# A change to a kernel

A Trainium2 kernel in Tile. Each change is traced through the code before it is run; then its result is given, and at the end why.

## The inputs

From the reference program:

~~~python
D_MODEL = 2048
BATCH = 1
SEQ = 256
DEPTH = 1
DEC_BATCH = 8
DEC_SEQ = 4
PAST_LEN = 2048
PAGE_SIZE = 128
HEAD_DIM = 128
CONV_DIM = D_MODEL // 4
CONV_W = 3
NSA_WIDTH = D_MODEL // 2
NSA_HEADS = NSA_WIDTH // HEAD_DIM
NSA_KV = 2
NSA_HPG = NSA_HEADS // NSA_KV
KV_WIDTH = NSA_KV * HEAD_DIM
MEM_HEADS = 4
MEM_WIDTH = MEM_HEADS * HEAD_DIM
N_MEM = 256
MIX_WIDTH = CONV_DIM + NSA_WIDTH + MEM_WIDTH
ROPE_DIM = HEAD_DIM // 4
ROPE_THETA = 500000.0
CMP_BLOCK = 64
SEL_BLOCK = 64
TOP_N = 16
WINDOW = 512
Q_BLOCK = 128
N_BRANCH = 3
N_KV_PARTS = 4
NORM_EPS = 1e-6
MASK_NEG = -1e30
FORCE = 1e9
ATTN_SCALE = HEAD_DIM ** -0.5
IN_SPLITS = (CONV_DIM, CONV_DIM, CONV_DIM, CONV_DIM,
             NSA_WIDTH, NSA_WIDTH, NSA_HEADS * N_BRANCH,
             KV_WIDTH * 6,
             MEM_WIDTH, MEM_WIDTH)
IN_WIDTH = sum(IN_SPLITS)
kernel_name = 'hymba_conv_nsa_mem_decode_step'
_drawn_inputs = setup_inputs
def setup_inputs(seed: int = 0) -> dict:
    key = jax.random.key(seed)
    ks = jax.random.split(key, 18)
    f32 = jnp.float32
    n_pages = PAST_LEN // PAGE_SIZE
    n_pool = (DEC_BATCH * n_pages * 5) // 4
    w_buf = min(WINDOW, PAST_LEN)
    def nrm(k, shape, s=1.0):
        return jax.random.normal(k, shape, f32) * s
    perm = jax.random.permutation(ks[6], n_pool)
    return {
        'x_prompt': nrm(ks[0], (BATCH, SEQ, D_MODEL)),
        'x_sample': nrm(ks[1], (DEC_BATCH, DEC_SEQ, D_MODEL)),
        'cache_kv': nrm(ks[2], (DEPTH, n_pool, PAGE_SIZE, N_KV_PARTS, NSA_KV, HEAD_DIM)),
        'cache_win': nrm(ks[3], (DEPTH, DEC_BATCH, w_buf, 2, NSA_KV, HEAD_DIM)),
        'state_conv': nrm(ks[4], (DEPTH, DEC_BATCH, CONV_W - 1, CONV_DIM)),
        'cache_mem': nrm(ks[5], (DEPTH, DEC_BATCH, N_MEM, 2, MEM_HEADS, HEAD_DIM)),
        'page_table': perm[:DEC_BATCH * n_pages].reshape(DEC_BATCH, n_pages).astype(jnp.int32),
        'mem_prompt': nrm(ks[7], (BATCH, N_MEM, D_MODEL)),
        'norm_g': 1.0 + nrm(ks[8], (DEPTH, D_MODEL), 0.02),
        'w_in': nrm(ks[9], (DEPTH, D_MODEL, IN_WIDTH), D_MODEL ** -0.5),
        'w_conv': nrm(ks[10], (DEPTH, CONV_W, CONV_DIM), CONV_W ** -0.5),
        'a_cmp': nrm(ks[11], (DEPTH, 2, CMP_BLOCK, HEAD_DIM), CMP_BLOCK ** -0.5),
        'w_cmp': nrm(ks[12], (DEPTH, 2, HEAD_DIM, HEAD_DIM), HEAD_DIM ** -0.5),
        'mem_norm_g': 1.0 + nrm(ks[13], (DEPTH, D_MODEL), 0.02),
        'w_mem_kv': nrm(ks[14], (DEPTH, D_MODEL, 2 * MEM_WIDTH), D_MODEL ** -0.5),
        'w_out': nrm(ks[15], (DEPTH, MIX_WIDTH, D_MODEL), MIX_WIDTH ** -0.5),
        'final_g': 1.0 + nrm(ks[16], (D_MODEL,), 0.02),
    }
def setup_inputs(seed=0):
    import zlib
    import numpy as np
    out = dict(_drawn_inputs(seed))
    spreads = {}
    factors = {'mem_norm_g': 7.728, 'final_g': 8.449}
    for name, (base, spread) in spreads.items():
        noise = np.random.default_rng([zlib.crc32(name.encode()), seed]).standard_normal(out[name].shape)
        drawn = base * np.exp(spread * noise) if base else spread * noise
        out[name] = __import__('jax').numpy.asarray(drawn.astype(out[name].dtype))
    for name, factor in factors.items():
        out[name] = (out[name] * factor).astype(out[name].dtype)
    return out
~~~

## The kernel

This version passes the check below. Parts that the changes do not touch are left out, as marked.

~~~python
import numpy as np
from contextlib import ExitStack
import concourse.bass as bass
import concourse.tile as tile
from concourse import mybir
from concourse.bass import ds
from concourse._compat import with_exitstack
F32 = mybir.dt.float32
F32R = mybir.dt.float32r
I32 = mybir.dt.int32
AF = mybir.ActivationFunctionType
ALU = mybir.AluOpType
AX = mybir.AxisListType
PSUM = bass.MemoryType.PSUM
SP = mybir.EngineType.SP
D = 2048
KT = 16
NTP = 256
NTS = 32
NT = NTP + NTS
NPG = 128
SCALE = 128 ** -0.5
EPS = 1e-6
NEG = -1e30
_CONST = [
    ("ng", KT), ("eps", 1), ("ones", 1), ("row", 1),
    ("ident", 128), ("causal", 256), ("rep", 128), ("newmask", 64), ("winmask", 4),
    ("cmpadd", 8), ("cmp01", 8), ("memadd", 2), ("mg", 2), ("mh", 4), ("gsel", 24), ("esel", 8), ("brsel", 3), ("bsel", 4), ("hsel", 8),
    ("cos", NT), ("sin", NT), ("fg", KT), ("acmp", 128), ("wcmp", 256), ("wconv", 12), ("sconv", 64),
# ... lines 30 to 36 left out
CE = _COFF["ident"][0]
# ... lines 38 to 40 left out
C_SEL = C_NS + 32
CS = C_SEL + 2048
CMP_LAG = 2
WAIT, AHEAD = 0.8, -1.5
BACKLOG = 1.6
NST = 6
T_C0, T_C1, T_K0, T_V0 = (24, 94), (94, 185), (67, 113), (128, 162)
T_MK, T_K1, T_MV, T_V1 = (111, 117), (165, 204), (230, 240), (259, 271)
T_WIN = (20, 31)
T_LAST = 4
LAST_PASS = 272
DMA_PIECE, DMA_LAG = 1.75, 4.0
CMP_GAP = 1.75
ISSUE = {"cmp_load": 1.5, "selk_load": 3.75, "selv_load": 0.0}
EARLY = 154
XSQ_AT = (7, 8, 10, 12, 13)
X_AT = (16, 17)
ON_SYNC = 14
KV_ORDER = (2, 4, 3, 5, 0, 1)
WR, WH, WL = 5, 3, 2
LOAD_AT = 21
# ... lines 62 to 71 stand in the diff
    one = pool("one", 1)
    xhl = pool("xhl", 1)
    pw = pool("pw", 1)
    pzt = pool("pzt", 2)
    pbig = pool("pbig", 3)
    psm = pool("psm", 2)
    pz = pool("pz", 2, space=PSUM)
    pss = pool("pss", 2, space=PSUM)
    ptr = pool("ptr", 2, space=PSUM)
    pos = pool("pos", 1, space=PSUM)
    pop = pool("pop", 1, space=PSUM)
    ctx.enter_context(tc.manual_schedule())
    now = [0]
    live = []
    at = [6.0, 6.0, 6.0, 6.0, 6.0]
    VEC, ACT, SYNC = 2, 3, 4
    kind = [None]
    def size(x):
        n = 1
        for w in x.shape[1:]:
            n *= w
        return n
    def matmul(out, a, b, **kw):
        n = size(out)
        k, t = ((0, n / 2400 + 0.0115) if b.dtype == F32R else (1, n * 0.00048 + 0.008) if out.shape[0] == 32
                else (2, max(0.21, n * 0.00143)))
        if k != kind[0]:
            at[0] += 0.2 if 1 in (k, kind[0]) else 0.08
        kind[0] = k
        at[0] += t
        nc.tensor.matmul(out, a, b, **kw)
    def transpose(out, a, b):
        kind[0] = 2
        at[0] += 0.107
        nc.tensor.transpose(out, a, b)
    class Timed:
        def __init__(self, engine, i, fixed, each):
            self.engine, self.i, self.fixed, self.each = engine, i, fixed, each
        def __getattr__(self, name):
            def call(*args, **kw):
                n = max(size(x) for x in args if hasattr(x, "shape"))
# ... lines 113 to 115 left out
    vec, act = Timed(nc.vector, VEC, 0.03, 0.0011), Timed(nc.scalar, ACT, 0.16, 0.00083)
# ... lines 117 to 127 left out
    def spawn(gen, delay=0):
        live.append([now[0] + delay, gen])
    def chunk():
        now[0] += 1
        for item in list(live):
            if item[0] <= now[0]:
                d = next(item[1], None)
                if d is None:
                    live.remove(item)
                else:
                    item[0] = now[0] + d
    def idle():
        at[0] += 1.4
        chunk()
    def take(name):
        while name in env:
            yield 1
        env[name] = True
    def small(w, name, bufs=2):
        return psm.tile([128, w], F32, name=name, tag=name, bufs=bufs)
    def zt(tag, name=None):
        return pzt.tile([128, NT], F32, name=name or tag, tag=tag)
    c = one.tile([128, CW], F32, name="cst")
    ptt = one.tile([1, 256], I32, name="ptt")
    rows_v = one.tile([128, 32], I32, name="rows_v")
    def C(name):
# ... lines 154 to 163 stand in the diff
        vec.scalar_tensor_tensor(r, t, 1.5, r, op0=ALU.add, op1=ALU.mult)
# ... lines 165 to 171 stand in the diff
        if s < NH:
            raws[s] = pw.tile([128, 1024], F32, name=f"w{s}", tag="wr", bufs=WR)
            if s > 1:
                (nc.gpsimd if s >= ON_SYNC else nc.sync).dma_start(raws[s], wsrc[s])
            loading(DMA_PIECE)
    def w_hi(s):
        if DIRECT <= s < NH and s not in his:
            his[s] = pw.tile([128, 1024], F32R, name=f"wh{s}", tag="wh", bufs=WH)
            act.activation(his[s], raws[s], AF.Copy)
# ... lines 181 to 187 stand in the diff
        for i, (hi, lo) in enumerate(halves):
            while N == NT and env.get("x", 0) < min(8 * i + 8, KT):
                idle()
            product_half(ps[:, :N], hi, lo, i == 0, i == len(halves) - 1)
        return ps[:, :N]
    def product_half(out, hi, lo, first, last):
        s = nhalf[0]
        nhalf[0] += 1
        w_hi(s + 2)
        w_lo(s + 1)
        wh, wl = his.pop(s), los.pop(s)
        mm = []
        for j in range(8):
            a = wh[:, j * 128:(j + 1) * 128]
            mm += [(j, a, hi(j)), (j + (0 if s > DIRECT + 1 else 4), a, lo(j)), (j + 8, wl[:, j * 128:(j + 1) * 128], hi(j))]
        mm.sort(key=lambda x: x[0])
        for n, (_, a, b) in enumerate(mm):
            if s == DIRECT and n == 0:
                w_load(s + WR)
            if n == LOAD_AT:
                w_load(s + WR + 1)
                next(x_next, None)
            matmul(out, a, b, start=(first and n == 0), stop=(last and n == 23))
            if n == 23 and LOW_FIRST <= s < NH - 18:
                w_lo(s + 2)
            if n % 12 == 11 and not (last and n == 23):
                chunk()
    half_of = lambda hi, lo, k0, N: (lambda j: hi[:, k0 + j, :N], lambda j: lo[:, k0 + j, :N])
    def first_tiles():
        z = [pz.tile([128, 512], F32, name=f"zf{i}", tag="z")[:, :256] for i in range(2)]
        for k0 in (0, 8):
            for i in range(2):
                s = nhalf[0]
                nhalf[0] += 1
                w_hi(s + 2)
                w_lo(s + 1)
                w = raws[s]
                for j in range(8):
                    matmul(z[i], w[:, j * 128:(j + 1) * 128], m_g(k0 + j, 1)[:, 0], start=(k0 + j == 0), stop=(k0 + j == 15))
                    if j == 7:
                        w_load(s + WR)
                        first_loads(s)
                        if s == 1:
# ... lines 231 to 237 left out
                            w_hi(4)
                            for k in (8, 12):
                                m_square(k)
                    if j == 3 or j == 7 and k0 == 0:
                        chunk()
                if k0 == 8:
                    yield z[i]
    def proj(hi, lo, N):
        return product([half_of(hi, lo, k0, N) for k0 in (0, 8)], N)
    pooled = [one.tile([128, 2, 2, 8, 4, 4], F32, name=f"pooled{i}") for i in range(2)]
    acmp = C("acmp").rearrange("p (k j) -> p k j", k=2)
    mixed = one.tile([128, KT, NT], F32, name="mixed")
    mkT = mixed[:, 8:12, 0:256]
    mvn = lambda s, h: mixed[:, 12 + 2 * s + h // 2, (h % 2) * 128:(h % 2 + 1) * 128]
    wcmp = C("wcmp").rearrange("p (k e) -> p k e", k=2)
# ... lines 253 to 263 left out
    def page_ids(first, n):
        _, vs = nc.values_load_multi_w_load_instructions(
            ptt[0:1, first:first + n], engines=[SP], min_val=0, max_val=159,
            skip_runtime_bounds_check_because="page ids lie within the pool by the table's meaning")
        return vs
    def load_pages(t, src, first, n):
        w = 1024 // n
        for i, v in enumerate(page_ids(first, n)):
            nc.sync.dma_start(t[:, i * w:(i + 1) * w], src[ds(v, 1)].rearrange("a p c -> p (a c)"))
    def cmp_load(s, n, t):
        load_pages(t, ckc, s * 2, 2)
    unsummed = []
    def cmp_use(s, t):
        t = t[0]
        tm = t.rearrange("p (pg kv r j) -> p pg kv r j", pg=2, kv=2, j=64)
        done = []
        for kv, eng in ((0, vec), (1, nc.gpsimd)):
            done.append(eng.tensor_tensor(tm[:, :, kv], tm[:, :, kv],
                                          acmp[:, kv].unsqueeze(1).unsqueeze(1).to_broadcast([128, 2, 4, 64]), op=ALU.mult).ins)
        tc.add_manual_dep(done[1], done[0].name, mybir.DependencyInfo(mybir.DependencyClass.Sync, mybir.DependencyReason.DATA),
                          reason="GpSimd's half after VectorE's")
        cmp_sum()
        unsummed.append((s, t))
        spawn(cmp_last(s), CMP_LAG)
# ... lines 288 to 294 left out
    def cmp_sum():
        if not unsummed:
            return
        s, t = unsummed.pop()
        pp, b = (s % 32) // 4, s % 4
        pv = pooled[s // 32].rearrange("p k g q b n -> p (k g) q b n")[:, :, pp, b]
        vec.tensor_reduce(pv.rearrange("p a (c n) -> p c a n", n=2), t.rearrange("p (c a n j) -> p c a n j", c=2, a=4, j=64),
                                axis=AX.X, op=ALU.add)
        used_up(cmp_use, s)
        if s % 32 == 31:
            spawn(dec_cmp(s // 32))
    def dec_cmp(hf):
        yield from until(VEC)
        while ("S", hf) not in env or hf and "first" not in env:
            yield 1
        t = ptr.tile([128, 512], F32, name=f"kcT{hf}", tag="t")
# ... lines 311 to 314 left out
        t = ptr.tile([128, 512], F32, name=f"vc{hf}", tag="t")
        for g in range(2):
            matmul(t[:, g * 128:(g + 1) * 128], pooled[hf][:, 1, g].rearrange("p q b n -> p (q b n)"), wcmp[:, 1], start=True, stop=True)
        act.activation(Vc, t[:, :256], AF.Copy)
        yield from until(VEC)
        S = env["S", hf]
        s = pss.tile([128, 512], F32, name=f"sc{hf}", tag="s")
        for g in range(2):
            for b in range(4):
                matmul(s[32 * b:32 * b + 32, 0:32], qcols(1, 4 * hf + b, g), kcT[:, g].rearrange("p (q b n) -> p q b n", q=8, b=4)[:, :, b, :],
                                 start=(g == 0), stop=(g == 1), skip_group_check=True)
        mx, nm, sm = small(1, "mx1"), small(1, "nm1"), small(1, "sm1")
        vec.tensor_reduce(mx, s[:, 0:32], axis=AX.X, op=ALU.max)
# ... lines 328 to 330 left out
        act.activation(S[:, 0:32], s[:, 0:32], AF.Exp, scale=SCALE, bias=nm, accum_out=sm)
# ... lines 332 to 336 left out
        t = ptr.tile([128, 512], F32, name=f"imp{hf}", tag="t")
        matmul(t[:, 0:32], C("rep"), S[:, 0:32], start=True, stop=True)
        imp = small(32, "imp", 1)
        vec.tensor_copy(imp, t[:, 0:32])
        yield 1
        v8, v16 = small(8, "v8"), small(8, "v16")
        iv = imp[:, 1:31]
# ... lines 344 to 348 left out
        madd = small(32, "madd", 1)
        vec.tensor_scalar(madd, imp, -1.0, NEG, op0=ALU.is_ge, op1=ALU.mult)
# ... lines 351 to 353 left out
        spawn(dec_softmax(hf), 1)
    def scores(hf, o, t, keys):
        s = pss.tile([128, 512], F32, name=f"sk{hf}", tag="s")
        keys = [keys(x) for x in t]
        for c0 in range(2):
            for g in range(2):
                for b in range(4):
                    matmul(s[32 * b:32 * b + 32, c0 * 256:c0 * 256 + 256], qcols(0, 4 * hf + b, g), keys[2 * c0 + b // 2](b % 2, g),
                           start=(g == 0), stop=(g == 1), skip_group_check=True)
        act.activation(env["S", hf][:, o:o + 512], s, AF.Copy)
    def selk_load(j, n, t):
        load_pages(t, ckk, j * 16 + n * 4, 4)
    def selk_use(j, t):
        hf, pp = j // 4, j % 4
        if pp == 0:
            while hf and not env.get(("decoded", 0)):
                yield 1
            env["S", hf] = pbig.tile([128, CS], F32, name=f"S{hf}", tag="S", bufs=1)
# ... lines 372 to 377 left out
    def wink_load(j, n, t):
        nc.sync.dma_start(t, wk[2 * j + n // 2, n % 2])
    def wink_use(hf, t):
# ... lines 381 to 386 left out
        S = env["S", hf]
        s = pss.tile([128, 512], F32, name=f"sn{hf}", tag="s")
        for j in range(2):
            for g in range(2):
                for b in range(4):
                    matmul(s[32 * b:32 * b + 32, 32 * j:32 + 32 * j], qcols(0, 4 * hf + b, g),
                                     kk[:, 2 * j + g, 256:288], start=(g == 0), stop=(g == 1), skip_group_check=True)
        nmask = C("newmask")[:, hf * 32:(hf + 1) * 32]
        vec.tensor_tensor(S[:, C_NS:C_NS + 32], s[:, 0:32], nmask, op=ALU.add)
        vec.tensor_tensor(S[:, C_NW:C_NW + 32], s[:, 32:64], nmask, op=ALU.add)
        w = S[:, C_NW - 4:C_NW]
        behind(VEC, ACT)
        vec.tensor_tensor(w, w, C("winmask"), op=ALU.add)
# ... lines 400 to 402 left out
    def dec_softmax(hf):
        while not env.get(("keys", hf)):
            yield 1
        S = env["S", hf]
        mx = small(8, "mx8")
        for i in range(4):
            sel = S[:, C_SEL + i * 512:C_SEL + (i + 1) * 512].rearrange("p (n j) -> p n j", j=64)
            vec.tensor_tensor(sel, sel, env["madd", hf][:, i * 8:i * 8 + 8].unsqueeze(2).to_broadcast([128, 8, 64]), op=ALU.add)
            vec.tensor_reduce(mx[:, i:i + 1], sel, axis=AX.XY, op=ALU.max)
            yield 1
        vec.tensor_scalar(S[:, 0:32], S[:, 0:32], gs[:, hf, 0:1], None, op0=ALU.mult)
        vec.tensor_reduce(mx[:, 4:5], S[:, C_NS:C_SEL], axis=AX.X, op=ALU.max)
        vec.tensor_reduce(mx[:, 5:6], S[:, C_WIN:C_NS], axis=AX.X, op=ALU.max)
# ... lines 416 to 434 left out
        X = small(128, "odr", 1)
# ... lines 436 to 481 left out
        nc.gpsimd.indirect_dma_start(t, None, ckv, bass.IndirectOffsetOnAxis(ap=rows_v[:, j * 4 + b:j * 4 + b + 1], axis=0))
# ... lines 483 to 510 left out
    def memk_use(j, t):
# ... lines 512 to 516 left out
        for h, x in enumerate(t):
            tv = x.rearrange("p (c s) -> p c s", c=4)
            for c_ in range(4):
                matmul(s[32 * c_:32 * c_ + 32, j * 256:(j + 1) * 256], qmz[:, c_, j, h, :], tv[:, c_], start=(h == 0), stop=(h == 3),
                       skip_group_check=True)
# ... lines 522 to 532 left out
        vec.tensor_reduce(mx, Sv, axis=AX.X, op=ALU.max)
# ... lines 534 to 536 left out
        act.activation(Sv, Sv, AF.Exp, scale=SCALE, bias=nm, accum_out=sm)
# ... lines 538 to 541 left out
        act.activation(Sv, Sv, AF.Copy, scale=sm)
# ... lines 543 to 608 left out
    buffers = [one.tile([128, 1024], F32, name=f"st{i}") for i in range(NST)]
    free = []
# ... lines 611 to 654 left out
            raw = pbig.tile([128, 1024], F32, name=f"rx{k0}", tag="big")
# ... lines 656 to 690 left out
    for _ in range(WARM):
# ... lines 692 to 697 left out
    wbg = qmz.rearrange("p c b h n -> p (c b h n)")[:, 0:KT * 32].rearrange("p (k n) -> p k n", n=32)
# ... lines 699 to 709 left out
        vec.tensor_tensor(macc, macc, m_flat(k), op=ALU.add)
# ... lines 711 to 764 left out
    GROUPS = ((0, 0), (128, 0), (160, 96))
    def token_rstd(dst, planes, n, lag):
        groups = [x for x in GROUPS if x[0] + 128 <= n]
        ps = pss.tile([128, 512], F32, name="ssq", tag="s")
# ... lines 769 to 779 left out
    def spread_tokens(out, r, groups):
        for i, (_, c0) in enumerate(groups):
            n = 128 - c0
            matmul(out[:, i * 128:i * 128 + n], r[:, i:i + 1].to_broadcast([128, 128]), ident[:, c0:], start=True, stop=True)
# ... lines 784 to 801 left out
    def sum_x():
        quarters = small(32, "imp", 1)
# ... lines 804 to 860 left out
        vec.tensor_scalar(gates, gates, 0.5, 0.5, op0=ALU.mult, op1=ALU.add)
# ... lines 862 to 883 left out
        vec.tensor_tensor(t2, r, cos, op=ALU.mult)
        yield 1
        vec.tensor_tensor(t1, t1, sin, op=ALU.mult)
        vec.tensor_tensor(t2, t1, t2, op=ALU.add)
# ... lines 888 to 909 left out
        if part in (2, 4):
# ... lines 911 to 925 left out
        if part in (0, 1):
# ... lines 927 to 930 left out
        if part in (3, 5):
# ... lines 932 to 955 left out
        act.activation(e, z, AF.Tanh, scale=0.5)
        vec.scalar_tensor_tensor(e, e, 1.0, z, op0=ALU.add, op1=ALU.mult)
# ... lines 958 to 1012 left out
    def prompt_mem(tt):
        P = pbig.tile([128, 4, 256], F32, name=f"Pm{tt}", tag="big")
        mx, nm, sm = small(4, "mx4"), small(4, "nm4"), small(4, "sm4")
        for hp in range(2):
            s = pss.tile([128, 512], F32, name=f"sm{tt}{hp}", tag="s")
# ... lines 1018 to 1020 left out
            vec.tensor_reduce(mx[:, 2 * hp:2 * hp + 2], s.rearrange("p (h s) -> p h s", h=2), axis=AX.X, op=ALU.max)
# ... lines 1022 to 1024 left out
            for h in range(2):
                i = 2 * hp + h
                act.activation(P[:, i, :], s[:, h * 256:(h + 1) * 256], AF.Exp, scale=SCALE, bias=nm[:, i:i + 1],
                                     accum_out=sm[:, i:i + 1])
# ... lines 1029 to 1031 left out
        vec.tensor_tensor(P, P, sm.unsqueeze(2).to_broadcast([128, 4, 256]), op=ALU.mult)
        yield from until(VEC)
        PT = pbig.tile([128, 2, 512], F32, name=f"PTm{tt}", tag="big")
        for s in range(2):
            t = ptr.tile([128, 512], F32, name=f"ptm{tt}{s}", tag="t")
            for h in range(4):
                transpose(t[:, h * 128:(h + 1) * 128], P[:, h, s * 128:(s + 1) * 128], ident)
            act.activation(PT[:, s, :], t, AF.Copy)
            yield from until(ACT)
        o = pop.tile([128, 512], F32, name=f"om{tt}", tag="o")
# ... lines 1042 to 1045 left out
        act.activation(mixed[:, 4:8, tt * 128:(tt + 1) * 128], o.rearrange("p (h t) -> p h t", h=4), AF.Copy)
    def prompt_cmp():
        rows = pbig.tile([128, 1024], F32, name="vrows", tag="big")[:, :192].rearrange("p (g r h n) -> p g r h n", g=2, r=3, h=8)
        vec.memset(rows, 0.0)
        for g in range(2):
            vec.tensor_copy(rows[:, g, :, 4 * g:4 * g + 4, :],
                                  pool_p[:, 1, g].unsqueeze(1).unsqueeze(1).to_broadcast([128, 3, 4, 4]))
        yield from until(VEC)
        t = ptr.tile([128, 512], F32, name="kcps", tag="t")
        matmul(t[:, 0:8], wcmp[:, 0], pool_p[:, 0].rearrange("p g n -> p (g n)"), start=True, stop=True)
        for g in range(2):
            matmul(t[0:96, 128 + g * 128:256 + g * 128], rows[:, g].rearrange("p r h n -> p (r h n)"), wcmp[:, 1], start=True, stop=True)
# ... lines 1058 to 1060 left out
        act.activation(v, t[0:96, 128:384], AF.Copy)
        vec.tensor_tensor(v[32:64], t[32:64, 128:384], v[32:64].bitcast(F32), op=ALU.subtract)
        yield from until(VEC)
        s = pss.tile([128, 512], F32, name="scp", tag="s")
        for i in range(4):
            matmul(s[32 * i:32 * i + 32, :], kcp[:, i // 2, :], qq[:, 2 * i:2 * i + 2, :].rearrange("p h t -> p (h t)"), start=True,
                   stop=True, skip_group_check=True)
        sT = pbig.tile([128, 1024], F32, name="scpT", tag="big")
        act.activation(sT[:, :512], s, AF.Copy)
        yield from until(ACT)
        t = ptr.tile([128, 512], F32, name="scpt", tag="t")
        for i in range(4):
            transpose(t[:, i * 128:(i + 1) * 128], sT[:, i * 128:(i + 1) * 128], ident)
        add = C("cmpadd").rearrange("p (a n) -> p a n", a=2)
        m01 = C("cmp01").rearrange("p (a n) -> p a n", a=2)
        tv = t.rearrange("p (h a i n) -> p a i h n", h=2, a=2, i=4)
        for a in range(2):
            vec.tensor_tensor(pc[:, a].rearrange("p (i h) n -> p i h n", h=2), tv[:, a, :, :, 0:4],
                                    add[:, a].unsqueeze(1).unsqueeze(1).to_broadcast([128, 4, 2, 4]), op=ALU.add)
        mx, sm = small(16, "mxc", 1), small(16, "smc", 1)
        pcv = pc.rearrange("p a h n -> p (a h) n")
        bc = lambda x: x.unsqueeze(2).to_broadcast([128, 16, 4])
        vec.tensor_reduce(mx, pcv, axis=AX.X, op=ALU.max)
        vec.tensor_tensor(pcv, pcv, bc(mx), op=ALU.subtract)
        yield 1
        act.activation(pcv, pcv, AF.Exp, scale=SCALE)
        yield 1
        vec.tensor_reduce(sm, pcv, axis=AX.X, op=ALU.add)
# ... lines 1089 to 1091 left out
        vec.tensor_tensor(pc, pc, m01.unsqueeze(2).to_broadcast([128, 2, 8, 4]), op=ALU.mult)
        for a in range(2):
            vec.tensor_tensor(pc3[:, a], pc[:, a].unsqueeze(1).to_broadcast([128, 3, 8, 4]),
                                    smv[:, a].unsqueeze(1).unsqueeze(3).to_broadcast([128, 3, 8, 4]), op=ALU.mult)
        yield from until(VEC)
    def prompt_nsa(g, tt):
        L = 128 * (tt + 1)
        acc = pop.tile([128, 512], F32, name=f"acc{g}{tt}", tag="o")
        t = ptr.tile([128, 512], F32, name=f"pct{g}{tt}", tag="t")
        transpose(t[0:96, 0:128], pc3[:, tt].rearrange("p r h n -> p (r h n)"), ident)
        pcT = pbig.tile([128, 1024], F32R, name=f"pcT{g}{tt}", tag="big")
        parts, own = pcT[0:96, 512:640], pcT[0:96, 0:512]
        act.activation(parts, t[0:96, 0:128], AF.Copy)
        behind(VEC, ACT)
        vec.tensor_tensor(parts[64:96], t[64:96, 0:128], parts[64:96].bitcast(F32), op=ALU.subtract)
        vec.tensor_tensor(own.rearrange("p (h t) -> p h t", h=4), parts.bitcast(F32).unsqueeze(1).to_broadcast([96, 4, 128]),
                                C("hsel")[0:96, 4 * g:4 * g + 4].unsqueeze(2).to_broadcast([96, 4, 128]), op=ALU.mult)
        yield from until(VEC)
        matmul(acc, vcp[:, g, :], own, start=True, stop=False, skip_group_check=True)
        causal = C("causal")
        for br in (1, 2):
            kT, vn = kk[:, 2 * (br - 1) + g, :], vnat[2 * br + 1]
            P = pbig.tile([128, 1024], F32, name=f"P{g}{tt}{br}", tag="big")[:, :4 * L].rearrange("p (h s) -> p h s", h=4)
            mx, nm, sm = small(4, "mx4"), small(4, "nm4"), small(4, "sm4")
            per = 4 // (tt + 1)
            for h0 in range(0, 4, per):
                s = pss.tile([128, 512], F32, name=f"s{g}{tt}{br}", tag="s")
# ... lines 1119 to 1121 left out
                vec.tensor_tensor(P[:, h0:h0 + per, :], s.rearrange("p (h s) -> p h s", h=per),
                                        causal[:, 256 - L:256].unsqueeze(1).to_broadcast([128, per, L]), op=ALU.add)
                yield 1
            vec.tensor_reduce(mx, P, axis=AX.X, op=ALU.max)
# ... lines 1126 to 1128 left out
            for h in range(4):
                act.activation(P[:, h, :], P[:, h, :], AF.Exp, scale=SCALE, bias=nm[:, h:h + 1], accum_out=sm[:, h:h + 1])
# ... lines 1131 to 1134 left out
            vec.tensor_tensor(P, P, sm.unsqueeze(2).to_broadcast([128, 4, L]), op=ALU.mult)
            yield from until(VEC)
            PT = pbig.tile([128, 1024], F32, name=f"PT{g}{tt}{br}", tag="big")
            for i in range(tt + 1):
                t = ptr.tile([128, 512], F32, name=f"pt{g}{tt}{br}{i}", tag="t")
                for h in range(4):
                    transpose(t[:, h * 128:(h + 1) * 128], P[:, h, i * 128:(i + 1) * 128], ident)
                act.activation(PT[:, i * 512:(i + 1) * 512], t, AF.Copy)
                yield from until(ACT)
            for i in range(tt + 1):
                matmul(acc, vn[:, i, g, :], PT[:, i * 512:(i + 1) * 512], start=False, stop=(br == 2 and i == tt),
                                 skip_group_check=True)
        act.activation(mixed[:, 8 + 4 * g:12 + 4 * g, tt * 128:(tt + 1) * 128], acc.rearrange("p (h t) -> p h t", h=4), AF.Copy)
    def prompt_mems():
# ... lines 1149 to 1151 left out
        free.append(mq.rearrange("p h t -> p (h t)"))
# ... lines 1153 to 1162 left out
    def then(gen):
        d = next(gen, None)
        if d is not None:
            spawn(gen, d)
        chunk()
    spawn(mem_rstd(), 8)
    spawn(sum_x(), 6)
    spawn(window_copies(), 3)
    for i, z in enumerate(first_tiles()):
        then(mem_tile(i, z))
    for i in range(2, 8):
        then(mem_tile(i, proj(*m_hl, 256)))
    qq = xhl.tile([128, 16, 256], F32, name="qq", tag="qk0")
    qk1 = xhl.tile([128, 4096], F32, name="qk1", tag="qk1")
    kk = qk1[:, 0:4 * NT].rearrange("p (i n) -> p i n", i=4)
    mq = qk1[:, 1152:2176].rearrange("p (h t) -> p h t", h=4)
    vnat = {3: qk1[:, 2176:2688].rearrange("p (s g d) -> p s g d", s=2, g=2),
            5: qk1[:, 2688:3200].rearrange("p (s g d) -> p s g d", s=2, g=2)}
    Sm = qk1[:, 3200:3712].rearrange("p (b s) -> p b s", b=2)
    for h in range(8):
        then(q_tile(h, proj(*x_hl, NT)))
    for h in range(4):
        then(mq_tile(h, proj(*x_hl, NT)))
    spawn(prompt_mems(), 1)
    for part in KV_ORDER:
        for g in range(2):
            then(kv_tile(part, g, proj(*x_hl, NT)))
    spawn(prompt_all(), 6)
    for i in range(4):
        for j in range(4):
            then(conv_tile(i, j, proj(*x_hl, NT)))
    for h in range(4):
        then(mem_gate(h, proj(*x_hl, NT)))
    y1 = {}
    def split_y1():
        while not env.get("prompt_done"):
            yield 1
        a = xhl.tile([128, 14, NT], F32R, name="y1a", tag="qk0")
        b = pbig.tile([128, 2, NT], F32R, name="y1b", tag="big")
        y1["hi"] = lambda j: a[:, j, :]
        y1["lo"] = lambda j: a[:, 8 + j, :] if j < 6 else b[:, j - 6, :]
        for j in range(8):
            n = NT if j < 4 else 256
            act.activation(y1["hi"](j)[:, :n], mixed[:, j, :n], AF.Copy)
            yield 1
            vec.tensor_tensor(y1["lo"](j)[:, :n], mixed[:, j, :n], y1["hi"](j)[:, :n].bitcast(F32), op=ALU.subtract)
        while not env.get("mem_decoded"):
            yield 1
        m = mixed[:, 4:8, 256:NT]
        vec.tensor_tensor(m, m, sg_m, op=ALU.mult)
        act.activation(a[:, 4:8, 256:NT], m, AF.Copy)
        for lo, j in ((a[:, 12:14, 256:NT], 4), (b[:, :, 256:NT], 6)):
            vec.tensor_tensor(lo, mixed[:, j:j + 2, 256:NT], a[:, j:j + 2, 256:NT].bitcast(F32), op=ALU.subtract)
        y1["done"] = True
    spawn(split_y1(), 2)
    for h in range(8):
        then(nsa_gate(h, proj(*x_hl, NT)))
    while "done" not in y1:
        idle()
    ysum = xhl.tile([128, KT, NT], F32, name="ysum", tag="x0")
    y2 = xhl.tile([128, KT, NT], F32R, name="y2", tag="x1")
    def split_y2(a, b):
        act.activation(y2[:, 0:8, a:b], mixed[:, 8:16, a:b], AF.Copy)
        vec.tensor_tensor(y2[:, 8:16, a:b], mixed[:, 8:16, a:b], y2[:, 0:8, a:b].bitcast(F32), op=ALU.subtract)
    def split_prompt():
        for a in range(0, 256, 64):
            split_y2(a, a + 64)
            yield 2
    def split_decode():
        while not (env.get(("decoded", 0)) and env.get(("decoded", 1))):
            yield 1
        vec.tensor_tensor(mixed[:, 8:16, 256:NT], mixed[:, 8:16, 256:NT], sg_n, op=ALU.mult)
        split_y2(256, NT)
        env["split"] = True
    def first_pass(n, z):
        act.activation(ysum[:, n, :], z, AF.Copy)
# ... lines 1239 to 1306 stand in the diff
    c["ident"] = np.eye(128, dtype=f)
    c["ones"] = np.ones((128, 1), f)
    i = np.arange(128)
    caus = np.where(i[None, :] <= i[:, None], 0.0, NEG).astype(f)
    c["causal"] = np.concatenate([np.zeros((128, 128), f), caus], 1)
    b, g, h, t = i // 32, (i // 16) % 2, (i // 4) % 4, i % 4
    c["rep"] = ((b[:, None] == b) & (g[:, None] == g) & (t[:, None] == t)).astype(f)
    c["hsel"] = (np.arange(8)[None] == (i // 4 % 8)[:, None]).astype(f)
    c["bsel"] = (np.arange(4)[None] == b[:, None]).astype(f)
    tok = np.arange(32)
    nm = [np.where((tok[None] // 4 == (b + 4 * hf)[:, None]) & (tok[None] % 4 <= t[:, None]), 0.0, NEG) for hf in range(2)]
    c["newmask"] = np.concatenate(nm, 1).astype(f)
    c["winmask"] = np.where(np.arange(4)[None] > t[:, None], 0.0, NEG).astype(f)
    n = np.arange(4)
    ok = np.stack([(n[None] + 1) * 64 <= (i + 128 * tt)[:, None] + 1 for tt in range(2)], 1)
    c["cmpadd"] = np.where(ok, 0.0, NEG).astype(f).reshape(128, 8)
    c["cmp01"] = ok.astype(f).reshape(128, 8)
    b2, mh = (i // 16) % 2, (i // 4) % 4
# ... lines 1325 to 1331 left out
    pos = np.concatenate([np.arange(256), np.tile(2048 + np.arange(4), 8)]).astype(f)
# ... lines 1333 to 1335 left out
    c["cos"] = np.concatenate([co, co] * 4)
    c["sin"] = np.concatenate([-si, si] * 4)
    c["row"] = (i % 32).astype(f)[:, None]
    c["eps"] = np.full((128, 1), EPS, f)
    return c
def _ktiles(w):
    n = w.shape[1] // 128
    return w.reshape(KT, 128, n, 128).transpose(2, 1, 0, 3).reshape(n, 128, KT * 128)
def _inputs(x_prompt, x_sample, cache_kv, cache_win, state_conv, cache_mem, page_table, mem_prompt,
            norm_g, w_in, w_conv, a_cmp, w_cmp, mem_norm_g, w_mem_kv, w_out, final_g):
    A = np.ascontiguousarray
    x = np.concatenate([x_prompt.reshape(NTP, D), x_sample.reshape(NTS, D)], 0)
    tr = lambda a: a.reshape(a.shape[0], KT, 128).transpose(2, 1, 0)
    vec = lambda a: a.reshape(KT, 128).T
    cs = _constants()
    cs["ng"], cs["fg"] = vec(norm_g), vec(final_g)
    cs["acmp"] = a_cmp[0].transpose(2, 0, 1).reshape(128, 128)
    cs["wcmp"] = w_cmp[0].transpose(1, 0, 2).reshape(128, 256)
    cs["wconv"] = w_conv[0].reshape(3, 4, 128).transpose(2, 1, 0).reshape(128, 12)
    cs["sconv"] = state_conv[0].reshape(8, 2, 4, 128).transpose(3, 2, 0, 1).reshape(128, 64)
    cst = np.concatenate([cs[n].reshape(128, w) for n, w in _CONST], 1)
    w = w_in[0]
    cols = np.cumsum([0, 512, 512, 512, 512, 1024, 1024, 24, 1536, 512, 512])
    ch, cb, cc, cg, q, ng, bg, kv, mq, mg = [w[:, cols[i]:cols[i + 1]] for i in range(10)]
    conv = [a[:, i * 128:(i + 1) * 128] for i in range(4) for a in (ch, cc, cb, cg)]
    parts = [kv[:, i * 256:(i + 1) * 256] for i in KV_ORDER]
# ... lines 1362 to 1367 stand in the diff
    ckv = ck[:, :, 3].reshape(160 * 32, 1024)
    cw = np.roll(cache_win[0], -4, 1).reshape(2, 4, 512, 2, 2, 128)
    wk = cw[:, :, :, 0].reshape(2, 2, 2, 2, 256, 2, 128).transpose(0, 3, 1, 6, 2, 5, 4).reshape(4, 2, 128, 1024)
    wv = cw[:, :, :, 1].reshape(2, 4, 128, 4, 256).transpose(0, 3, 2, 1, 4).reshape(2, 4, 128, 1024)
    cm = cache_mem[0].reshape(4, 2, 256, 2, 4, 128)
    mk = cm[:, :, :, 0].transpose(1, 3, 4, 0, 2).reshape(2, 4, 128, 1024)
    mv = cm[:, :, :, 1].reshape(4, 2, 2, 128, 2, 256).transpose(4, 1, 2, 3, 0, 5).reshape(2, 4, 128, 1024)
# ... lines 1375 to 1388 stand in the diff
    wv = r["o_wv"].reshape(2, 4, 128, 4, 2, 128).transpose(0, 3, 2, 1, 4, 5).reshape(8, 512, 2, 128)
# ... lines 1390 to 1396 stand in the diff
def kernel(**inputs):
    import concourse.bacc as _bacc
    from concourse.bass_utils import run_bass_kernel_spmd as _run
    arrays = _inputs(**{k: np.asarray(v) for k, v in inputs.items()})
    nc = _bacc.Bacc("TRN2", target_bir_lowering=False, num_devices=1)
    args = [nc.dram_tensor(n, a.shape, mybir.dt.from_np(a.dtype), kind="ExternalInput").ap() for n, a in arrays.items()]
    args += [nc.dram_tensor(n, s, F32, kind="ExternalOutput").ap() for n, s in _OUTS.items()]
    with tile.TileContext(nc) as tc:
        decode_step(tc, *args)
    r = _run(nc, [arrays], core_ids=[0])
    return _outputs(r.results[0])
~~~

## The check

Each version is built for the chip and then run in the instruction-level simulator with its race detector on. The run must end, and the outputs must be finite and agree with the reference within bounds. A version can fail by a data race, a semaphore race, a deadlock, NaN or inf, wrong values, a read of memory that it has not written, or a refusal by the build. The simulator fills memory that was never written with NaN and refuses most reads of bytes that still belong to an earlier tile. Tile gives a tile its slot at its first write; tiles of one tag take their slots in the order in which the code first writes them, while other ready work may be reordered; a deadlock over slots is found when the kernel is built. The race detector takes semaphore waits and drains, with what follows from them, as order. Queue order serves between TensorE's matmuls and transposes, except in the row-tile case below; on another engine it does not order a compute instruction's write after an earlier compute instruction's read, whatever the distance. It also counts as data races, when nothing orders them, two engines on one PSUM bank and 32-partition quadrant, reads included; two matmuls from different row tiles of one tiling mode into one bank and quadrant; and two Pool instructions in which different Q7 cores both read or both write the same 16 partitions, the cores being counted from each operand's start partition. A wait on an engine's compute instruction covers its earlier compute instructions. Most reads of SBUF or PSUM bytes last written under another tensor's name are refused, padding included.

## Change 1, to the kernel above

~~~diff
--- before.py
+++ after.py
@@ -62,10 +62,11 @@
 DIRECT = 4
 WARM = 3
 LOW_FIRST = 22
-TAIL_BUSY = (5, 7)
-OUT_PIECES = (1, 2, 2, 3, 3, 3, 2)
+TAIL_BUSY = (4, 3, 3)
+DT = 12
+ROWS = 512
 @with_exitstack
-def decode_step(ctx, tc, xT, xN, xD, memT, cst, w_in, w_mem, w_out, w_bg, pt, ptv, ckc, ckk, ckv, wk, wv, mk, mv,
+def decode_step(ctx, tc, xT, xN, xD, xL, fgl, memT, cst, w_in, w_mem, w_out, w_bg, pt, ptv, ckc, ckk, ckv, wk, wv, mk, mv,
                 o_y, o_kv, o_mem, o_conv, o_wk, o_wv):
     nc = tc.nc
     pool = lambda name, bufs, **kw: ctx.enter_context(tc.tile_pool(name=name, bufs=bufs, **kw))
@@ -154,10 +155,13 @@
         o, w = _COFF[name]
         return c[:, o:o + w]
     ident = C("ident")
-    def rsqrt(r, ssq):
+    def rsqrt(r, ssq, rest=None):
         v, t = small(3, "yv", 1)[:, :r.shape[1]], small(3, "yt", 1)[:, :r.shape[1]]
-        act.activation(r, ssq, AF.Sqrt, scale=1.0 / D, bias=C("eps"))
-        vec.tensor_scalar(v, ssq, 1.0 / D, EPS, op0=ALU.mult, op1=ALU.add)
+        act.activation(r, ssq, AF.Sqrt, scale=1.0 / D, bias=C("eps") if rest is None else rest)
+        if rest is None:
+            vec.tensor_scalar(v, ssq, 1.0 / D, EPS, op0=ALU.mult, op1=ALU.add)
+        else:
+            vec.scalar_tensor_tensor(v, ssq, 1.0 / D, rest, op0=ALU.mult, op1=ALU.add)
         vec.reciprocal(r, r)
         vec.tensor_tensor(t, r, r, op=ALU.mult)
         vec.scalar_tensor_tensor(t, t, -0.5, v, op0=ALU.mult, op1=ALU.mult)
@@ -165,7 +169,8 @@
     half = lambda w, i: w[:, i * 1024:(i + 1) * 1024]
     wsrc = [half(w[i], j) for w, n in ((w_mem, 8), (w_in, 52)) for i in range(n) for j in range(2)]
     wsrc[:4] = [wsrc[i] for i in (0, 2, 1, 3)]
-    wsrc += [half(w_out[i], j) for j in range(2) for i in range(16)]
+    for j in range(2):
+        wsrc += [half(w_out[i], j) for i in range(DT)] + [half(w_out[DT + 2 * j + i // 2], i % 2) for i in range(4)]
     raws, his, los = {}, {}, {}
     NH = len(wsrc)
     def w_load(s):
@@ -181,7 +186,7 @@
     def w_lo(s, eng=None):
         if DIRECT <= s < NH and s not in los:
             los[s] = pw.tile([128, 1024], F32R, name=f"wl{s}", tag="wl", bufs=WL)
-            (eng or vec).tensor_tensor(los[s], raws.pop(s), his[s].bitcast(F32), op=ALU.subtract)
+            (eng or vec).tensor_tensor(los[s], raws[s], his[s].bitcast(F32), op=ALU.subtract)
     nhalf = [0]
     def product(halves, N):
         ps = pz.tile([128, 512], F32, name=f"z{nhalf[0]}", tag="z")
@@ -1239,68 +1244,168 @@
         return
         yield
     def residual():
-        for n in range(0, 16, 3):
-            m = min(3, 16 - n)
+        for n in range(0, DT, 3):
+            m = 3
             t = pbig.tile([128, 1024], F32, name=f"xr{n}", tag="big")[:, :m * NT].rearrange("p (m t) -> p m t", m=m)
             nc.sync.dma_start(t, xT[:, n:n + m, :])
             yield 3
             vec.tensor_tensor(ysum[:, n:n + m, :], ysum[:, n:n + m, :], t, op=ALU.add)
             yield 1
-    def busy(n):
-        for _ in range(n):
-            matmul(rb[:, :NT], y2[:, 0, 0:128], y2[:, 0, :], start=True, stop=True)
+    yl = ysum[:, DT:, :].rearrange("p k n -> p (k n)")
+    part = (yl[:, 0:ROWS], yl[:, ROWS:2 * ROWS], yl[:, 2 * ROWS:])
+    def rows(z, w, k, y, g, first, last):
+        wh, wl = w
+        hi, lo = y
+        mm = [(a(k + i)[:, 128 * g:128 * g + 128], w[:, i * ROWS:(i + 1) * ROWS])
+              for a, w in ((hi, wh), (lo, wh), (hi, wl)) for i in range(2)]
+        for i, (a, b) in enumerate(mm):
+            matmul(z, a, b, start=first and i == 0, stop=last and i == 5)
+    def next_weights():
+        s = nhalf[0]
+        nhalf[0] += 1
+        w_hi(s + 2)
+        w_lo(s + 1)
+        return s, (his.pop(s), los.pop(s))
+    def row_tiles():
+        return [pz.tile([128, ROWS], F32, name=f"zr{nhalf[0]}_{g}", tag="z") for g in range(2)]
+    def first_rows():
+        z = row_tiles()
+        y = y1["hi"], y1["lo"]
+        for p in range(4):
+            s, w = next_weights()
+            for g in range(2):
+                rows(z[g], w, 2 * p, y, g, p == 0, p == 3)
+                if g == 1:
+                    w_load(s + WR + 1)
+                if p == 3:
+                    vec.tensor_tensor(part[g], z[g], part[g], op=ALU.add)
+                chunk()
     acc = zt("C", "yacc")
-    rb = pss.tile([128, 512], F32, name="rb", tag="s")
-    ssq = pss.tile([128, 512], F32, name="ssqy", tag="s")
-    def sum_tokens(sq, first):
-        for i, (o, _) in enumerate(GROUPS):
-            matmul(ssq[:, i:i + 1], sq[:, o:o + 128], C("ones"), start=(first and i == 0), stop=(not first and i == 2),
-                   skip_group_check=True)
     def second_pass(n, z):
         y = ysum[:, n, :]
         vec.tensor_tensor(y, z, y, op=ALU.add)
-        if n < 15:
-            yield 1
+        yield 1
         if n == 0:
             act.activation(acc, y, AF.Square)
         else:
             s = zt("B", "ysq")
-            if n < 15:
-                act.activation(s, y, AF.Square)
-                vec.tensor_tensor(acc, acc, s, op=ALU.add)
-            else:
-                act.activation(s[:, :128], y[:, :128], AF.Square)
-                vec.tensor_tensor(s[:, 128:], y[:, 128:], y[:, 128:], op=ALU.mult)
-                busy(TAIL_BUSY[0])
-                sum_tokens(s, False)
+            act.activation(s, y, AF.Square)
+            vec.tensor_tensor(acc, acc, s, op=ALU.add)
         act.activation(y, y, AF.Copy, scale=C("fg")[:, n:n + 1])
-        if n == 12:
+        if n == DT - 3:
             act.activation(small(1, "mx1"), C("eps"), AF.Sqrt)
-        if n == 14:
-            yield 1
-            sum_tokens(acc, True)
     spawn(split_prompt(), 2)
     spawn(split_decode(), 1)
-    for n in range(16):
-        if n == 12:
-            spawn(residual())
+    for n in range(DT):
+        if n == 8:
+            nc.sync.dma_start(yl, xL)
         then(first_pass(n, product([(y1["hi"], y1["lo"])], NT)))
+    spawn(residual())
+    first_rows()
     while "split" not in env:
         idle()
-    for n in range(16):
-        then(second_pass(n, product([(lambda j: y2[:, j, :], lambda j: y2[:, 8 + j, :])], NT)))
+    y2hl = lambda j: y2[:, j, :], lambda j: y2[:, 8 + j, :]
+    wr = {}
+    for n in range(DT):
+        if n in (2, 3, 4, 5):
+            wr[n - 2] = buffers[n - 1]
+            nc.sync.dma_start(wr[n - 2], wsrc[NH - 20 + n - 2])
+        elif n == 6:
+            nc.sync.dma_start(buffers[0][:, :640], fgl)
+        then(second_pass(n, product([y2hl], NT)))
+    z = row_tiles()
+    zd = ptr.tile([128, 512], F32, name="zd", tag="t")
+    rb = pss.tile([128, 512], F32, name="rb", tag="s")
+    ssq = pss.tile([128, 512], F32, name="ssqy", tag="s")
+    idl = ptr.tile([128, 512], F32, name="idl", tag="t")
+    scratch = buffers[5]
+    fgr = (buffers[0][:, 0:ROWS], buffers[0][:, 0:ROWS], buffers[0][:, ROWS:640])
+    yo = xhl.tile([128, 4096], F32, name="yo", tag="qk1")
+    yod = pbig.tile([128, 1024], F32, name="yod", tag="big")[:, :512]
+    out = (yo[:, 0:2048], yo[:, 2048:4096], yod)
+    rest, sums2 = small(3, "yrest", 1), small(3, "ysums", 1)
+    quarters = small(32, "imp", 1)
+    vec.tensor_reduce(quarters, ident.rearrange("p (q t) -> p t q", t=32), axis=AX.X, op=ALU.add)
+    def busy(n):
+        for _ in range(n):
+            matmul(idl[:, :NT], y2[:, 0, 0:128], y2[:, 0, :], start=True, stop=True)
+    def decode_rows(half):
+        y = mixed[:, 8 * half:8 * half + 8, 256:NT]
+        for j in range(8):
+            for q in range(4):
+                o = (j % 2) * ROWS + 128 * q
+                matmul(zd[32 * q:32 * q + 32, :128], y[:, j, :], wr[4 * half + j // 2][:, o:o + 128],
+                       start=(half == 0 and j == 0), stop=(half == 1 and j == 7), skip_group_check=True)
+    def squares(g, z):
+        w = part[g].shape[1]
+        vec.tensor_tensor(part[g], z, part[g], op=ALU.add)
+        act.activation(scratch[:, :w], part[g], AF.Square, accum_out=sums2[:, g:g + 1])
+        vec.tensor_tensor(part[g], part[g], fgr[g], op=ALU.mult)
+    def factors(g, ssq):
+        r = small(1, f"yr{g}", 1)
+        rsqrt(r, ssq, rest[:, g:g + 1])
+        return r
+    def spread_rows(g, r):
+        n, k = (128, 128) if g < 2 else (32, 32)
+        matmul(rb[:, g * 128:g * 128 + n], r[:k].to_broadcast([k, 128]), ident[:k, :n], start=True, stop=True)
+    def scale_rows(g, r, eng):
+        w = part[g].shape[1]
+        o = out[g].shape[1] - w
+        act.activation(out[g][:, o:], part[g], AF.Copy, scale=r)
+        eng.dma_start(o_y[:, g * 2048 + o:g * 2048 + o + w], out[g][:, o:])
+    def scale_tiles(g, a, b, eng):
+        n = 128 if g < 2 else 32
+        yv = out[g][:, a * n:b * n]
+        vec.tensor_tensor(yv.rearrange("p (m t) -> p m t", t=n), ysum[:, a:b, g * 128:g * 128 + n],
+                          rb[:, g * 128:g * 128 + n].unsqueeze(1).to_broadcast([128, b - a, n]), op=ALU.mult)
+        eng.dma_start(o_y[:, g * 2048 + a * n:g * 2048 + b * n], yv)
+    for p in range(4):
+        wr[4 + p] = raws[NH - 4 + p]
+    y = y2hl
+    s, w4 = next_weights()
+    rows(z[0], w4, 0, y, 0, True, False)
+    chunk()
+    rows(z[1], w4, 0, y, 1, True, False)
+    w_hi(s + 3)
+    w_lo(s + 2)
+    los[s + 3] = pbig.tile([128, 1024], F32R, name="wl_last", tag="big")
+    vec.tensor_tensor(los[s + 3], wr[7], his[s + 3].bitcast(F32), op=ALU.subtract)
+    chunk()
     while live:
         idle()
-    r = small(3, "yr")
-    rsqrt(r, ssq[:, 0:3])
+    ws = [(his.pop(s + i), los.pop(s + i)) for i in (1, 2, 3)]
+    rows(z[0], ws[0], 2, y, 0, False, False)
+    rows(z[0], ws[1], 4, y, 0, False, False)
+    for i, a in enumerate((acc[:, 0:128], acc[:, 128:256], acc[:, 256:NT].unsqueeze(1).to_broadcast([128, 4, 32]))):
+        matmul(ssq[:, i:i + 1], a, C("ones"), start=True, stop=True, skip_group_check=True)
+    rows(z[0], ws[2], 6, y, 0, False, True)
+    vec.tensor_scalar(rest, ssq[:, 0:3], 1.0 / D, EPS, op0=ALU.mult, op1=ALU.add)
+    squares(0, z[0])
+    decode_rows(0)
+    r0 = factors(0, sums2[:, 0:1])
+    rows(z[1], ws[0], 2, y, 1, False, False)
+    rows(z[1], ws[1], 4, y, 1, False, False)
+    spread_rows(0, r0)
+    rows(z[1], ws[2], 6, y, 1, False, True)
+    scale_rows(0, r0, nc.sync)
+    for a in range(0, DT, 4):
+        scale_tiles(0, a, a + 4, nc.sync)
+    squares(1, z[1])
+    decode_rows(1)
+    r1 = factors(1, sums2[:, 1:2])
+    busy(TAIL_BUSY[0])
+    spread_rows(1, r1)
+    squares(2, zd[:, :128])
+    scale_rows(1, r1, nc.scalar)
+    matmul(ssq[:, 3:4], quarters.unsqueeze(1).to_broadcast([128, 4, 32]), sums2[:, 2:3], start=True, stop=True)
+    scale_tiles(1, 0, 4, nc.sync)
+    r2 = factors(2, ssq[:, 3:4])
     busy(TAIL_BUSY[1])
-    spread_tokens(rb, r, GROUPS)
-    n = 0
-    for i, m in enumerate(OUT_PIECES):
-        yv = ysum[:, n:n + m, :]
-        vec.tensor_tensor(yv, yv, rb[:, :NT].unsqueeze(1).to_broadcast([128, m, NT]), op=ALU.mult)
-        (nc.sync if i % 2 else nc.scalar).dma_start(o_y[:, n:n + m, :], yv)
-        n += m
+    spread_rows(2, r2)
+    scale_tiles(1, 4, 8, nc.sync)
+    scale_rows(2, r2, nc.scalar)
+    scale_tiles(1, 8, 12, nc.sync)
+    scale_tiles(2, 0, 12, nc.sync)
 def _constants():
     f = np.float32
     c = {}
@@ -1362,6 +1467,11 @@
     wcat = np.concatenate([q, mq] + parts + conv + [mg, ng], 1)
     wbg = np.concatenate([bg, np.zeros((D, 8), w.dtype)], 1).reshape(KT, 128, 32).transpose(1, 0, 2)
     wo = np.concatenate([w_out[0][0:512], w_out[0][1536:2048], w_out[0][512:1536]], 0)
+    wl = wo[:, 128 * DT:].reshape(8, 2, 128, ROWS).transpose(0, 2, 1, 3).reshape(4, 2, 128, 2 * ROWS)
+    last = x[:, 128 * DT:]
+    xl = np.concatenate([last[0:128], last[128:256], last[NTP:].reshape(NTS, 4, 128).transpose(1, 0, 2).reshape(128, 128)], 1)
+    fl = final_g.reshape(-1)[128 * DT:]
+    fgl = np.concatenate([np.broadcast_to(fl, (128, ROWS)), fl.reshape(4, 128).repeat(32, 0)], 1)
     ck = cache_kv[0]
     ckc = ck[:, :, 0:2].transpose(0, 4, 2, 3, 1).reshape(160, 128, 512)
     ckk = ck[:, :, 2].transpose(0, 3, 2, 1).reshape(160, 128, 256)
@@ -1375,14 +1485,19 @@
     pt = np.concatenate([page_table.reshape(2, 4, 8, 2).transpose(0, 2, 1, 3).reshape(1, 128),
                          page_table.reshape(2, 4, 16).transpose(0, 2, 1).reshape(1, 128)], 1)
     ptv = page_table.reshape(2, 4, 4, 4).transpose(3, 0, 2, 1).reshape(4, 32).repeat(32, 0)
-    return dict(xT=A(tr(x)), xN=A(x[:NTP]), xD=A(x[NTP:].reshape(NTS, 4, 512).transpose(1, 0, 2).reshape(128, 512)),
+    return dict(xT=A(tr(x)), xN=A(x[:NTP]), xD=A(x[NTP:].reshape(NTS, 4, 512).transpose(1, 0, 2).reshape(128, 512)), xL=A(xl), fgl=A(fgl),
                 memT=A(np.concatenate([vec(mem_norm_g), tr(mem_prompt.reshape(256, D)).reshape(128, KT * 256)], 1)), cst=A(cst), w_in=A(_ktiles(wcat)),
-                w_mem=A(_ktiles(w_mem_kv[0])), w_out=A(_ktiles(wo)), w_bg=A(wbg), pt=A(pt), ptv=A(ptv), ckc=A(ckc), ckk=A(ckk), ckv=A(ckv),
+                w_mem=A(_ktiles(w_mem_kv[0])), w_out=A(np.concatenate([_ktiles(wo[:, :128 * DT]), wl.transpose(0, 2, 1, 3).reshape(4, 128, 2048)], 0)), w_bg=A(wbg), pt=A(pt), ptv=A(ptv), ckc=A(ckc), ckk=A(ckk), ckv=A(ckv),
                 wk=A(wk), wv=A(wv), mk=A(mk), mv=A(mv))
-_OUTS = dict(o_y=(128, KT, NT), o_kv=(12, 128, NT), o_mem=(8, 128, 256), o_conv=(128, 72), o_wk=(4, 2, 128, 1024),
+_OUTS = dict(o_y=(128, KT * NT), o_kv=(12, 128, NT), o_mem=(8, 128, 256), o_conv=(128, 72), o_wk=(4, 2, 128, 1024),
              o_wv=(2, 4, 128, 1024))
 def _outputs(r):
-    y = r["o_y"].transpose(1, 0, 2).reshape(D, NT)
+    groups = []
+    for a, n in ((r["o_y"][:, :2048], 128), (r["o_y"][:, 2048:4096], 128), (r["o_y"][:, 4096:], NTS)):
+        head = a[:, :DT * n].reshape(128, DT, n).transpose(2, 1, 0).reshape(n, DT * 128)
+        tail = a[:, DT * n:].reshape(128 // n, n, 4 * n).transpose(1, 0, 2).reshape(n, ROWS)
+        groups.append(np.concatenate([head, tail], 1))
+    y = np.concatenate(groups, 0)
     kv = r["o_kv"].reshape(6, 2, 128, NT).transpose(3, 0, 1, 2)
     conv = r["o_conv"].reshape(128, 4, 18).transpose(2, 1, 0).reshape(18, 512)
     wk = r["o_wk"].reshape(2, 2, 2, 128, 2, 2, 256).transpose(0, 2, 4, 1, 6, 5, 3).reshape(8, 512, 2, 128)
@@ -1390,7 +1505,7 @@
     win = np.stack([wk, wv], 2)[:, :508]
     win = np.concatenate([win, kv[NTP:, 4:6].reshape(8, 4, 2, 2, 128)], 1)
     A = np.ascontiguousarray
-    return (A(y[:, :NTP].T).reshape(1, NTP, D), A(y[:, NTP:].T).reshape(8, 4, D), A(kv[:NTP, 0:4])[None, None],
+    return (A(y[:NTP]).reshape(1, NTP, D), A(y[NTP:]).reshape(8, 4, D), A(kv[:NTP, 0:4])[None, None],
             A(kv[:NTP, 4:6])[None, None], A(conv[0:2])[None, None],
             A(r["o_mem"].reshape(2, 4, 128, 256).transpose(3, 0, 1, 2))[None, None],
             A(kv[NTP:, 0:4]).reshape(1, 8, 4, 4, 2, 128), A(win)[None], A(conv[2:18]).reshape(1, 8, 2, 512))
~~~

### Trace

1. Hunks in order.
   - Constants: `DT = 12`, `ROWS = 512`, three `TAIL_BUSY` entries, and arguments `xL`, `fgl`.
   - `rsqrt` takes `rest`, a [128,1] bias.
   - `wsrc` reorders the `w_out` halves.
   - `w_lo` indexes `raws[s]` instead of popping it.
   - `residual` runs over 12 planes. `yl`/`part` view `ysum`. `rows`, `next_weights` and `first_rows` use tags z, wh, wl and wr.
   - `second_pass` covers 12 tiles.
   - The driver loads `xL`, and reuses `buffers[0..5]`, `qk1` (`yo`), `big` (`yod`, `wl_last`), ptr (`zd`, `idl`) and pss (`rb`, `ssq`).
   - Host side: `wl`, `xl`, `fgl`, and the `o_y` layout and its decoding.

2. Is `rsqrt` right with `rest`? `rest = ssq/D + EPS` holds the first 1536 features. Sqrt computes `scale*sum + rest`, and `v` is the same sum, so the Newton step uses the full mean. For group 2, ssq is in PSUM and rest in SBUF, so VectorE has one PSUM input. ScalarE and VectorE both read that bank, and Tile serializes same-bank pairs of two engines. Closed.

3. Weight order. 16 + 104 = 120 halves precede `w_out`, and 2*(12+4) = 32 follow, so NH = 152. For j=0, 120..131 are tiles and 132..135 rows. For j=1, 136..147 are tiles and 148..151 rows. Host `wl` index a holds k-tiles 2a and 2a+1. `w_out[DT + 2*j + i//2]`, half i%2, is a = 4j+i, so j=0 gives k-tiles 0..7 and j=1 gives 8..15. `rows(z, w, 2*p, ...)` multiplies `a(k+i)` by `w[:, i*ROWS:...]`, which matches. The array remains (12+4,128,2048).

4. Does keeping `raws[s]` hold a slot? `first_tiles` already takes `w = raws[s]` without popping, and release goes by accessors. At s=132 `w_load(138)` reuses the slot of 133, whose low part was issued at s=131 (`LOW_FIRST <= s < NH - 18`, 131 < 134). At s=133 `w_lo(134)` takes the wl slot of 132, whose `rows` are already emitted. In the middle, s=140 loads 146 into 141's slot after `w_lo(141)`. The last load is 151, at s=145. `wr[4+p]` then names raws 148..151, four of the five last slots, and nothing later writes that tag.

5. Final weights: s=148 issues `w_hi(150)` and `w_lo(149)`, and pops 148. Both `rows` with `w4` come before `w_hi(151)`, which needs his[148]'s slot among three, and before `w_lo(150)`, which needs los[148]'s among two. los[151] goes to `big`. Every wait points backwards in code, so no slot cycle. The pops of 149, 150 and 151 all find entries.

6. `part`: 4*288 = 1152 = 512+512+128. `nc.sync.dma_start(yl, xL)` at n==8 follows `first_pass(0)`, so `ysum` already has its slot, and it writes every byte of `yl` under that name. First and second passes now write only planes 0..11. `xl` gives tokens 0..127, 128..255, then partition 32q+t for decode feature block q. Host `fgl` uses the same order through `repeat(32, 0)`.

7. Can residual arrive after a square? Counting chunks from the spawn, DMAs are at 1, 5, 9, 13 and adds at 4, 8, 12, 16. `first_rows` makes 8 chunks. Product n then makes one mid chunk and one in `then`, so n squares no earlier than chunk 10+2n: 10, 16, 22, 28 for n = 0, 3, 6, 9. All adds come first. `y1b` in `big` is read through `first_rows`; only two residual tiles are written by then. The `w_load` loads are on gpsimd here, so even a waiting sync DMA could not block them.

8. z tiles: `first_rows` accumulates z[0], z[1] in separate banks, start at p==0, stop at p==3, each added at p==3. The final pair starts with `w4` and stops with `ws[2]`. The ssq matmuls between them use another bank.

9. Decode rows: `zd[32*q:...]` has four column tiles, K=128. The first_mm clear is bank × quadrant per the Trainium skill's PSUM page, so one start per q at half 0, j 0 suffices. Both halves of `mixed[..., 256:NT]` were gated in place by `sg_m`/`sg_n` before `y1["done"]` and `split`. wr[0..3] are buffers 1..4, DMA-written at n=2..5; `decoded` for both halves and `mem_decoded` precede. The streamer lines are left out, but none of the printed consumers remains. `scratch` is written only as output; buffers[0] columns 0..639 are filled by `fgl`.

10. Sums: ssq column 2 uses acc[256:288] broadcast to [128,4,32], giving partition 32r+t. `quarters[p,t]` is 1 where p%32 == t, so column 3 sums the four blocks of sums2 and replicates them. Is the 3-D stationary legal? It is 128 columns through zero and unit steps along the free dims, partitions only from dim 0. The "imp" tile is rewritten after both decoded halves.

11. Spreads: g=0,1 use K=128, g=2 K=32 with `ident[:32,:32]`, all into `rb`. Could the K=32 one collide with a different row tile? No other 32-row tile writes that bank, so it is not a conflict within one tiling mode. VectorE reads of `rb` from `scale_tiles(1, 0, 4)` precede `spread_rows(2)`; the same-bank dependency orders PE after them. `idl` is never read.

12. Outputs: `yo` takes tag qk1 at equal size, after the prompt and decode readers. Widths are 1536+512 and 384+128; offsets 0, 2048, 4096, end 4608 = 16*288. `scale_tiles` pieces 0..4, 4..8, 8..12 plus `scale_rows` cover everything. Host head transposes (p,m,t) to (t,m,p), tail (q,t,c) to (t,q,c). Argument order matches the dictionary. Added SBUF is a few tiny psm tags.

13. No step found a failure. The riskiest access is the late read of raws 148..151 and buffers 1..4 in `decode_rows`; `w_load`'s bound `s < NH` and the `split` loop before the reloads close it. Remaining doubt lies in the broadcast stationary and the left-out stream lines. The forecast is a pass.

Verdict before the run: it passes the check (chance of passing: 85 in 100).

### Result

The version was refused by the build.

~~~text
AssertionError: matmul: the stationary operand (lhsT) lowers to [[288, 128], [0, 4], [1, 32]], which must be a [K, M] pattern with exactly one free dimension (got 3 dims including the partition dim); slice or rearrange lhsT so its free dims merge (the compiler back end: "RHS AP can only have one free dimension")
  line 1520, in kernel: decode_step(tc, *args)
  line 1380, in decode_step: matmul(ssq[:, i:i + 1], a, C("ones"), start=True, stop=True, skip_group_check=True)
  line 103, in matmul: nc.tensor.matmul(out, a, b, **kw)
~~~

## Trying a fix

The message refuses the stationary operand at `matmul(ssq[:, i:i + 1], a, C("ones"), ...)`: [[288, 128], [0, 4], [1, 32]]. The 288 is the row step of `acc`, 128 its partitions; `unsqueeze(1).to_broadcast([128, 4, 32])` on `acc[:, 256:NT]` adds [0, 4] before [1, 32]. Steps 0 and 1 cannot merge, so two free dimensions remain where one is allowed. Step 10 called that legal. The change's broadcast line set it off; `quarters.unsqueeze(1).to_broadcast([128, 4, 32])` is the same slip. A repair can put the same 32 sums into four partition blocks from a plain [128, 32] operand. Four matmuls, each into `ssq[32 * q:32 * q + 32, ...]`, do that as `decode_rows` does, without a copy in SBUF or another wait on VectorE.

~~~diff
--- before.py
+++ after.py
@@ -1377,6 +1377,8 @@
     rows(z[0], ws[0], 2, y, 0, False, False)
     rows(z[0], ws[1], 4, y, 0, False, False)
-    for i, a in enumerate((acc[:, 0:128], acc[:, 128:256], acc[:, 256:NT].unsqueeze(1).to_broadcast([128, 4, 32]))):
-        matmul(ssq[:, i:i + 1], a, C("ones"), start=True, stop=True, skip_group_check=True)
+    for i in range(2):
+        matmul(ssq[:, i:i + 1], acc[:, 128 * i:128 * i + 128], C("ones"), start=True, stop=True, skip_group_check=True)
+    for q in range(4):
+        matmul(ssq[32 * q:32 * q + 32, 2:3], acc[:, 256:NT], C("ones"), start=True, stop=True, skip_group_check=True)
     rows(z[0], ws[2], 6, y, 0, False, True)
     vec.tensor_scalar(rest, ssq[:, 0:3], 1.0 / D, EPS, op0=ALU.mult, op1=ALU.add)
@@ -1398,5 +1400,6 @@
     squares(2, zd[:, :128])
     scale_rows(1, r1, nc.scalar)
-    matmul(ssq[:, 3:4], quarters.unsqueeze(1).to_broadcast([128, 4, 32]), sums2[:, 2:3], start=True, stop=True)
+    for q in range(4):
+        matmul(ssq[32 * q:32 * q + 32, 3:4], quarters, sums2[:, 2:3], start=True, stop=True, skip_group_check=True)
     scale_tiles(1, 0, 4, nc.sync)
     r2 = factors(2, ssq[:, 3:4])
~~~

Both stationary operands now have one free dimension of 32, and the four blocks fill all 128 partitions of columns 2 and 3. Each `start` clears written-bits in its own quadrant only, and the finished columns keep their data. All eight matmuls use K=128, so no second row tile enters the bank, and no tile is added. What remains is a fault that the refusal hid, in slots, left-out stream lines or the K=32 spread; a pass is likelier. Chance of passing: 77 in 100.

The patched version passed the check.

The pass confirms that the four-block matmuls are accepted and give values within the bounds; it was not run on a chip. The patch cures the fault for the check. The two hunks were tested only together. It gives up the single matmul for each of columns 2 and 3: six more matmuls enter the TensorE queue. Spreading both operands into 128 dense columns with VectorE first would be another way to mend.

## Why change 1 failed

The rule comes from the message: a matmul's stationary operand must be a [K, M] pattern with exactly one free dimension, and a total of 128 columns does not by itself satisfy it. Before the change, `sum_tokens` passed the plain slice `sq[:, o:o + 128]`, and `spread_tokens` broadcast a single column, so each had one free dimension.

On a chip. The build refuses this version, so no program exists and nothing reaches a chip.

The trace in hindsight. Step 10 went wrong. It asked "Is the 3-D stationary legal?" and took a legal column total and a legal partition dimension to settle the matter. The partition rule, which the Trainium skill states on its SBUF page, does not limit how many free dimensions a matmul's stationary operand may have. The question was the right one, for both broadcasts, but the reason given does not answer it. Step 13 still named the broadcast stationary as a doubt, yet ranked the late reads of `raws` and of buffers 1..4 as riskiest and forecast a pass.

The printed code gave a hint. Other stationaries are flattened before use, as in `pooled[hf][:, 1, g].rearrange("p q b n -> p (q b n)")` and `rows[:, g].rearrange("p r h n -> p (r h n)")`. Writing out steps and counts for the new operand would have shown two that cannot merge. The patched version keeps the sums that step 10 intended, so its partition arithmetic held; only the operand's form was at fault. The counts in steps 3 and 6 hold on recount.

To carry over. When a change passes a sliced, broadcast or rearranged view as a matmul's stationary operand, write out its [step, count] pairs and check that all free dimensions merge into one; a zero-step repeat around a run of several columns does not.
